# One hybrid RWKV and mLSTM layer with gated output and feed-forward

A Trainium2 kernel in Tile, and a series of changes to it. Each change is traced through the code, then its result is given.

In the first phase `emit_jobs` streams projection weights through two `wraw` slots, splits each into a high part on ScalarE and a low part on VectorE, and forms every projection product from three TensorE matmuls into PSUM; the RWKV block generators and the mLSTM heads hang on the jobs as `after` functions. The second phase runs 24 jobs that apply the gates, add the output projection to `xres` and collect sums of squares in `acc`. The feed-forward layer then computes its first matrix product for each of 16 weight pairs by seven products of combined quarter blocks, which `split1` and `prod` prepare and `ffn1_step` adds into `s1`, `u2`, `u4` and `c22`. `hidden` applies the squared ReLU, `ffn2_step` adds the second layer into `xres`, and `final` normalises and stores `yT`. Semaphores between engines follow from the tile accesses in code order, and tiles that share a tag share that tag's slots.

## The inputs

The reference program's inputs, by name, type and shape:

~~~text
x_prompt: float32 [1, 1024, 1024]
x_sample: float32 [8, 1, 1024]
state_rwkv_shift: float32 [1, 8, 1024]
state_rwkv_wkv: float32 [1, 8, 8, 64, 64]
state_mlstm_C: float32 [1, 8, 4, 128, 128]
state_mlstm_n: float32 [1, 8, 4, 128]
state_mlstm_m: float32 [1, 8, 4]
state_mlstm_conv: float32 [1, 8, 3, 512]
norm_mix_g: float32 [1, 1024]
w_in: float32 [1, 1024, 5384]
r_mu: float32 [1, 1792]
r_w0: float32 [1, 512]
r_w2: float32 [1, 64, 512]
r_a0: float32 [1, 512]
r_a2: float32 [1, 64, 512]
r_g2: float32 [1, 128, 512]
r_kk: float32 [1, 512]
r_ka: float32 [1, 512]
r_rk: float32 [1, 8, 64]
r_gn_w: float32 [1, 512]
r_gn_b: float32 [1, 512]
r_up: float32 [1, 512, 1024]
m_conv_w: float32 [1, 4, 512]
m_conv_b: float32 [1, 512]
m_wq: float32 [1, 4, 128, 128]
m_wk: float32 [1, 4, 128, 128]
m_i_b: float32 [1, 4]
m_f_b: float32 [1, 4]
m_gn_w: float32 [1, 512]
m_skip: float32 [1, 512]
m_up: float32 [1, 512, 1024]
gate_b: float32 [1, 2048]
w_out: float32 [1, 1024, 1024]
norm_ffn_g: float32 [1, 1024]
ffn_w1: float32 [1, 1024, 4096]
ffn_w2: float32 [1, 4096, 1024]
norm_final_g: float32 [1024]
~~~

## The kernel

This version passes the check below. Parts that the changes do not touch are left out, as marked.

~~~python
import math
from contextlib import ExitStack
import concourse.bass as bass
import concourse.tile as tile
from concourse import mybir
from concourse._compat import with_exitstack
F32 = mybir.dt.float32
F32R = mybir.dt.float32r
AF = mybir.ActivationFunctionType
ALU = mybir.AluOpType
PSUM = bass.MemoryType.PSUM
DRAM = bass.MemoryType.DRAM
D = 1024
T = 1024
NS = 8
NT = T + NS
NX = NT + NS
KD = D // 128
FF = 4 * D
RH, RD = 8, 64
MH, MD = 4, 128
C = 64
NB = 4
BT = NB * C
GN = 344
GROUPS = [(0, 344), (344, 688), (688, 1032)]
RGROUPS = [(0, 344), (344, 688), (688, 1040)]
KAPPA = math.exp(-0.5)
RMS_EPS = 1e-6
R_GN_EPS = 64e-5
M_GN_EPS = 1e-5
PCOLS = {}
_off = 0
for _n, _w in [("mu", 14), ("w0", 4), ("a0", 4), ("kk", 4), ("ka", 4), ("rk", 4), ("gnw", 4), ("gnb", 4),
               ("cw", 16), ("cb", 4), ("mgnw", 4), ("mskip", 4), ("gateb", 16), ("g1", 8), ("g2", 8), ("g3", 8),
               ("ib", 1), ("fb", 1)]:
    PCOLS[_n] = _off
    _off += _w
NPAR = _off
CCOLS = {}
_off = 0
for _n, _w in [("id", 128), ("mG", 128), ("l2", 64), ("l4", 64), ("l8", 64), ("l16", 64), ("l32", 64), ("m1", 64),
               ("i64", 64), ("ones64", 128), ("cm", 128), ("rst", BT)]:
    CCOLS[_n] = _off
    _off += _w
NCON = _off
def host_consts():
    import numpy as np
    c = np.zeros((128, NCON), np.float32)
    def put(name, a):
        c[: a.shape[0], CCOLS[name] : CCOLS[name] + a.shape[1]] = a
    p = np.arange(128)
    s = p % 64
    t = np.arange(64)
    put("id", np.eye(128))
    put("mG", np.concatenate([t[None] > s[:, None], t[None] >= s[:, None]], 1))
    for m in (2, 4, 8, 16, 32):
        put(f"l{m}", (s[:, None] // (2 * m) == t[None] // (2 * m)) & (s[:, None] // m == t[None] // m + 1))
    put("m1", (s[:, None] % 2 == 0) & (t[None] == s[:, None] + 1))
    put("i64", s[:, None] == t[None])
    put("ones64", p[:, None] // 64 == p[None] // 64)
    put("cm", np.where(p[None] >= p[:, None], 0.0, -1e30))
    r = np.ones((128, BT))
    r[:, ::C] = 0
    put("rst", r)
    return c
@with_exitstack
def hybrid_step(ctx: ExitStack, tc: tile.TileContext, I: dict, O: dict):
    nc = tc.nc
    V, S, G, PE = nc.vector, nc.scalar, nc.gpsimd, nc.tensor
    dma = nc.sync.dma_start
    cp = ctx.enter_context(tc.tile_pool(name="cp", bufs=1))
    xp = ctx.enter_context(tc.tile_pool(name="xp", bufs=1))
    wp = ctx.enter_context(tc.tile_pool(name="wp", bufs=2))
    dp = ctx.enter_context(tc.tile_pool(name="dp", bufs=1, space=DRAM))
    rctx = ExitStack()
    gp = rctx.enter_context(tc.tile_pool(name="gp", bufs=6))
    ps = rctx.enter_context(tc.tile_pool(name="ps", bufs=1, space=PSUM))
    rp = rctx.enter_context(tc.tile_pool(name="rp", bufs=1))
    con = rp.tile([128, NCON], F32, name="con")
    ones = cp.tile([128, 128], F32, name="ones")
    par = cp.tile([128, NPAR], F32, name="par")
    bias = cp.tile([128, 8], F32, name="bias")
    par2 = cp.tile([128, 18], F32, name="par2")
    xo = cp.tile([128, KD, 9], F32, name="xo")
    d_gate = dp.tile([16, 128, NT], F32, name="d_gate")
    d_yr = dp.tile([4, 128, NT], F32, name="d_yr")
    d_sp = dp.tile([6, NS, 512], F32, name="d_sp")
    d_sy = dp.tile([NS, 512], F32, name="d_sy")
    def P(name, i=0, rows=slice(0, 128)):
        c0 = PCOLS[name] + i
        return par[rows, c0 : c0 + 1]
    def K(name, w, rows=slice(0, 128)):
        c0 = CCOLS[name]
        return con[rows, c0 : c0 + w]
    ident = K("id", 128)
    def mm(out, lhsT, rhs, start, stop):
        PE.matmul(out, lhsT, rhs, start=start, stop=stop)
    def tt(out, a, b, op):
        V.tensor_tensor(out, a, b, op)
    def stt(out, a, s, b, op0, op1):
        V.scalar_tensor_tensor(out, a, s, b, op0, op1)
    def act(out, in_, f, **kw):
        return S.activation(out, in_, f, **kw)
    def log_exp_set(after=None):
        if after is None:
            S.preload_act_table_set("natural_log_exp_and_others")
            return
        with tc.issue_after(after.ins):
            S.preload_act_table_set("natural_log_exp_and_others")
    MUL, ADD, SUB, MAX, MIN = ALU.mult, ALU.add, ALU.subtract, ALU.max, ALU.min
    def bank(tag, name, bufs):
        return ps.tile([128, 512], F32, name=name, tag=tag, bufs=bufs)
    def bmain():
        return bank("mm", "psm", 2)
    def bb():
        return bank("b", "psb", 3)
    def bt():
        return bank("t", "pst", 1)
    def bs():
        return bank("s", "pss", 1)
    def by():
        return bank("y", "psy", 1)
    def gst(name, dt=F32):
        return gp.tile([128, 360], dt, name=name, tag="gst")
    dma(par[:], I["par"])
    G.memset(ones[:], 1.0)
    log_exp_set()
    for i, v in enumerate([RMS_EPS, R_GN_EPS, M_GN_EPS, 1.0, 10.0 * math.log(2.0)]):
        G.memset(bias[:, i : i + 1], v)
    B_RMS, B_RGN, B_MGN, B_ONE, B_KK = (bias[:, i : i + 1] for i in range(5))
    def wload(src):
        raw = wp.tile([128, KD, 128], F32, name="wraw", tag="wraw")
        dma(raw[:], src)
        return raw
    def wsplit(raw):
        hi = wp.tile([128, KD, 128], F32R, name="whi", tag="whi")
        lo = wp.tile([128, KD, 128], F32R, name="wlo", tag="wlo")
        act(hi[:], raw[:], AF.Copy)
        tt(lo[:], raw[:], hi[:].bitcast(F32), SUB)
        return hi, lo
    def mm3(pt, n, w, ks, acts, c0, first=True, last=True):
        hi, lo = w
        for i, (k, a) in enumerate(zip(ks, acts)):
            xh, xl = a
            f, l = first and i == 0, last and i == len(ks) - 1
            mm(pt[:, :n], hi[:, k, :], xh[:, c0 : c0 + n], f, False)
            mm(pt[:, :n], hi[:, k, :], xl[:, c0 : c0 + n], False, False)
            mm(pt[:, :n], lo[:, k, :], xh[:, c0 : c0 + n], False, l)
    def R(shape, name, tag=None, bufs=1, dt=F32):
        return rp.tile(shape, dt, name=name, tag=tag or name, bufs=bufs)
# ... lines 152 to 162 left out
    for k in range(KD):
        xh = xp.tile([128, NX], F32R, name=f"xh{k}", tag=f"x{2 * k}")
        xl = xp.tile([128, NX], F32R, name=f"xl{k}", tag=f"x{2 * k + 1}")
        xa.append((xh, xl))
    def rms_rstd(src, n, alloc):
        pt = bb()
        for k in range(KD):
            sq = alloc("sq")
            act(sq[:, :n], src(k), AF.Square)
            mm(pt[:, :n], ones[:], sq[:, :n], k == 0, k == KD - 1)
        rs = alloc("rs")
        act(rs[:, :n], pt[:, :n], AF.Ln, scale=1.0 / D, bias=B_RMS)
        act(rs[:, :n], rs[:, :n], AF.Exp, scale=-0.5)
        return rs
# ... lines 177 to 212 left out
    def evac_copy(dst, off=0):
        def f(g, pt):
            c0, c1 = GROUPS[g]
            act(dst[:, off + c0 : off + c1], pt[:, : c1 - c0], AF.Copy)
        return f
    def evac_gate(ti):
        def f(g, pt):
            c0, c1 = GROUPS[g]
            t = gst("gt")
            act(t[:, : c1 - c0], pt[:, : c1 - c0], AF.Identity, bias=P("gateb", ti))
            dma(d_gate[ti, :, c0:c1], t[:, : c1 - c0])
        return f
    def emit_jobs(js):
        n = len(js)
        raws, ws = {}, {}
        def load(i):
            if i < n and i not in raws:
                raws[i] = js[i]["load"]() if "load" in js[i] else wload(js[i]["src"])
        def split(i):
            if i < n and i not in ws:
                load(i)
                ws[i] = js[i]["split"](raws[i]) if "split" in js[i] else wsplit(raws[i])
        load(0)
        load(1)
        split(0)
        for i, j in enumerate(js):
            load(i + 2)
            split(i + 1)
            w = ws.pop(i)
            raws.pop(i)
            j["run"](w)
            for f in j.get("after", ()):
                f()
    def proj(src, groups, evac, after=(), **kw):
        def run(w):
            for g, (c0, c1) in enumerate(groups):
                pt = bmain()
                mm3(pt, c1 - c0, w, range(KD), xa, c0)
                evac(g, pt)
        return dict(src=src, run=run, after=list(after), **kw)
# ... lines 253 to 258 left out
    def lora_post():
        act(lw[0:64, :], lw[0:64, :], AF.Tanh)
        log_exp_set(act(sxg[:], sxg[:], AF.Sigmoid))
# ... lines 262 to 266 left out
    def rwkv_alloc(hp):
        rt[hp] = R([128, NT], "r", tag=["r", "xm"][hp % 2])
        kt_[hp] = R([128, NT], "k", tag=["k", "so"][hp % 2])
        vt_[hp] = R([128, NT], "v", bufs=2)
# ... lines 271 to 289 left out
    def rwkv_front(hp, q):
# ... lines 291 to 294 left out
        W = BT + NS
# ... lines 296 to 304 left out
        pk = bb()
        mm(pk[:, :n], K("ones64", 128), sq[:, :n], True, True)
        rn = R([128, W], "rnq")
        V.tensor_scalar_max(rn[:, :n], pk[:, :n], 1e-24)
        act(rn[:, :n], rn[:, :n], AF.Ln, scale=2.0 ** 20)
        act(rn[:, :n], rn[:, :n], AF.Exp, scale=-0.5, bias=B_KK)
        kk = rn
        stt(kk[:, :n], k[:, cs], P("kk", hp), rn[:, :n], MUL, MUL)
        k2 = R([128, W], "k2q")
        V.tensor_scalar(k2[:, :n], a, P("ka", hp), par2[:, 14 + hp : 15 + hp], MUL, ADD)
        tt(k2[:, :n], k2[:, :n], k[:, cs], MUL)
        nk = R([128, W], "nkq")
        stt(nk[:, :n], kk[:, :n], -1.0, a, MUL, MUL)
        rk = R([128, W], "sqq")
        stt(rk[:, :n], r[:, cs], P("rk", hp), k2[:, :n], MUL, MUL)
        pk2 = bb()
        mm(pk2[:, :n], K("ones64", 128), rk[:, :n], True, True)
        yb = R([128, W], "ybq", bufs=2)
        tt(yb[:, :n], v[:, cs], pk2[:, :n], MUL)
        if q == 3:
            e = slice(BT, BT + NS)
            act(spk[:, 0, hp, :], sg[:, e], AF.Exp, scale=-KAPPA)
            for i, src in enumerate([kk[:, e], nk[:, e], k2[:, e], r[:, T:NT], v[:, T:NT]]):
                G.tensor_copy(spk[:, i + 1, hp, :], src)
            G.tensor_copy(syb[:, hp, :], yb[:, e])
        c = R([128, BT], "cq")
        V.tensor_tensor_scan(c[:], K("rst", BT), sg[:, :BT], 0.0, MUL, ADD)
        c3 = c[:].rearrange("p (j t) -> p j t", j=NB)
        e1 = R([128, NB, 65], "e1q")
# ... lines 334 to 339 left out
        def v3(x):
            return x.rearrange("p (j t) -> p j t", j=NB)
        ar = R([128, NB, 2, 64], "ar", bufs=2)
        tt(ar[:, :, 0, :], v3(kk[:, :BT]), e1[:, :, 0:64], MUL)
        tt(ar[:, :, 1, :], v3(r[:, t0 : t0 + BT]), e1[:, :, 1:65], MUL)
        bk = R([128, NB, 2, 64], "bk")
        for h, (sb, sk) in ((0, (1, 0)), (1, (0, 1))):
            hr = slice(64 * h, 64 * h + 64)
            tt(bk[hr, :, sb, :], v3(nk[hr, :BT]), e2[hr], MUL)
            tt(bk[hr, :, sk, :], v3(k2[hr, :BT]), e2[hr], MUL)
        yield
        gt = R([128, NB, 2, 128], "gt", bufs=2)
        for h in (0, 1):
            hr = slice(64 * h, 64 * h + 64)
            pg = bb()
            pg3 = pg[:].rearrange("p (j c) -> p j c", j=NB)
            for j in range(NB):
                mm(pg3[:, j, :], bk[hr, j, :, :], ar[hr, j, :, :], True, True)
            tt(gt[:, :, h, :], pg3, K("mG", 128).unsqueeze(1).to_broadcast([128, NB, 128]), MUL)
        bkd = R([128, NB, 2, 64], "bkd")
        tt(bkd[:].rearrange("p j s t -> p j (s t)"), bk[:].rearrange("p j s t -> p j (s t)"),
           e1[:, :, 64:65].to_broadcast([128, NB, 128]), MUL)
        bkt = R([128, NB, 128], "bkt", bufs=2)
        pt = bb()
# ... lines 364 to 378 left out
        act(u[64:128, 1:NB, 1, :], pv3[64:128, 0 : NB - 1, 64:128], AF.Copy)
        if q < 3:
            act(un[64:128, 0, 1, :], pv3[64:128, NB - 1, 64:128], AF.Copy)
        if q == 0:
            pz = bb()
            mm(pz[64:128, 0:64], v[64:128, 0:64], K("i64", 64, slice(64, 128)), True, True)
            act(u[64:128, 0, 1, :], pz[64:128, 0:64], AF.Copy)
        tm = R([128, NB, 64], "tm")
        zt = R([128, NB, 64], "zt")
        yt = R([128, NB, 64], "yt")
        z6 = R([128, NB, 64], "z6", bufs=2)
        def bc(name):
            return K(name, 64).unsqueeze(1).to_broadcast([128, NB, 64])
        for h in (0, 1):
            hr = slice(64 - 64 * h, 128 - 64 * h)
            tt(zt[hr], gt[hr, :, h, 0:64], K("m1", 64, hr).unsqueeze(1).to_broadcast([64, NB, 64]), MUL)
        tt(zt[:], zt[:], bc("i64"), ADD)
        V.transpose(tm[:], zt[:])
        for m in (2, 4, 8, 16, 32):
            yield
            py = bt()
            py3 = py[:, 0:BT].rearrange("p (j c) -> p j c", j=NB)
            for j in range(NB):
                for h in (0, 1):
                    hr = slice(64 - 64 * h, 128 - 64 * h)
                    mm(py3[hr, j, :], gt[hr, j, h, 0:64], tm[hr, j, :], True, True)
            tt(yt[:], py3, bc(f"l{m}"), MUL)
            pq = bt()
            pq3 = pq[:, 0:BT].rearrange("p (j c) -> p j c", j=NB)
            for j in range(NB):
                for h in (0, 1):
                    hr = slice(64 - 64 * h, 128 - 64 * h)
                    if m < 32:
                        mm(pq3[hr, j, :], zt[hr, j, :], yt[hr, j, :], True, True)
                    else:
                        mm(pq3[hr, j, :], yt[hr, j, :], zt[hr, j, :], True, True)
            if m < 32:
                tt(tm[:], tm[:], pq3, ADD)
                V.transpose(zt[:], tm[:])
            else:
                tt(z6[:], zt[:], pq3, ADD)
        ctxs[hp, q] = (ar, gt, bkt, z6, ecl, yb)
    def rwkv_back(hp, q):
        v = vt_[hp]
        t0 = q * BT
        n = BT + (NS if q == 3 else 0)
        cs = slice(t0, t0 + n)
        lwg = lwt[hp]
        u = uv[hp, q]
        ar, gt, bkt, z6, ecl, yb = ctxs.pop((hp, q))
        pyy = by()
        yy = pyy[:, 0:BT].rearrange("p (j c) -> p j c", j=NB)
        s0 = S_st[hp]
        for j in range(NB):
            yield
            p3 = bs()
            for h in (0, 1):
                hr, ho = slice(64 * h, 64 * h + 64), slice(64 - 64 * h, 128 - 64 * h)
                mm(p3[ho, 0:64], ar[hr, j, 0, :], s0[hr, :], True, False)
            for h in (0, 1):
                hr, ho = slice(64 * h, 64 * h + 64), slice(64 - 64 * h, 128 - 64 * h)
                mm(p3[ho, 0:64], gt[hr, j, h, 0:64], u[hr, j, h, :], False, True)
            xs = R([128, 64], "xs", bufs=2)
            V.tensor_copy(xs[:], p3[:, 0:64])
# ... lines 443 to 447 left out
            for h in (0, 1):
                hr = slice(64 * h, 64 * h + 64)
                mm(p3[hr, 128:192], bkt[:, j, hr], u[:, j, h, :], True, True)
            s1 = R([128, 64], "S", tag=f"S{hp % 2}", bufs=2)
            stt(s1[:], s0[:], ecl[:, j : j + 1], p3[:, 128:192], MUL, ADD)
            for h in (0, 1):
                hr = slice(64 * h, 64 * h + 64)
                mm(yy[hr, j, :], s0[hr, :], ar[hr, j, 1, :], True, False)
            for h in (0, 1):
                hr = slice(64 * h, 64 * h + 64)
                mm(yy[hr, j, :], u[:, j, h, :], gt[:, j, h, 64:128], False, True)
            s0 = s1
        S_st[hp] = s0
        yield
        y = R([128, BT], "yq")
        act(y[:], pyy[:, 0:BT], AF.Copy)
        pm = bb()
        mm(pm[:, 0:BT], K("ones64", 128), y[:], True, True)
        stt(y[:], pm[:, 0:BT], -1.0 / RD, y[:], MUL, ADD)
        y2 = R([128, BT], "y2q")
        act(y2[:], y[:], AF.Square)
        pvv = bb()
        mm(pvv[:, 0:BT], K("ones64", 128), y2[:], True, True)
        act(y2[:], pvv[:, 0:BT], AF.Ln, scale=1.0 / RD, bias=B_RGN)
        act(y2[:], y2[:], AF.Exp, scale=-0.5)
        tt(y[:], y[:], y2[:], MUL)
        V.tensor_scalar(y[:], y[:], P("gnw", hp), P("gnb", hp), MUL, ADD)
        tt(y[:], y[:], yb[:, 0:BT], ADD)
        pgg = bb()
        mm(pgg[:, :n], lwg[:], sxg[:, cs], True, True)
        tt(v[:, t0 : t0 + BT], y[:], pgg[:, 0:BT], MUL)
        if q == 3:
            act(sgg[:, hp, :], pgg[:, BT : BT + NS], AF.Copy)
            dma(d_yr[hp, :, 0:T], v[:, 0:T])
            dma(O["pwkv"][hp], s0[:])
# ... lines 483 to 501 left out
        def bk_(i):
            return sv[:, i, :].unsqueeze(1).to_broadcast([128, 8, 64])
# ... lines 504 to 531 left out
        def f2(x):
            return x.rearrange("p h b -> p (h b)")
# ... lines 534 to 550 left out
    NH = 512
# ... lines 552 to 559 left out
    MA, MB = slice(0, 4), slice(32, 36)
    MC, MD_ = slice(64, 68), slice(96, 100)
    def mgate_load():
        raw = R([128, KD, 8], "wraw8")
        dma(raw[:], I["wg"])
        return raw
    def mgate_split(raw):
        hi = wp.tile([128, KD, 128], F32R, name="whi", tag="whi")
        lo = wp.tile([128, KD, 128], F32R, name="wlo", tag="wlo")
        G.memset(hi[:].bitcast(F32), 0.0)
        G.memset(lo[:].bitcast(F32), 0.0)
        for i in (0, 1):
            act(hi[:, :, 32 * i : 32 * i + 4], raw[:, :, 4 * i : 4 * i + 4], AF.Copy)
            tt(lo[:, :, 32 * i : 32 * i + 4], raw[:, :, 4 * i : 4 * i + 4], hi[:, :, 32 * i : 32 * i + 4].bitcast(F32), SUB)
        return hi, lo
    def mgate_evac(g, pt):
        c0, c1 = GROUPS[g]
        if g == 0:
            mst["rw1"] = R([128, NT], "rw1")
            mst["rows"] = R([128, T], "rows")
        act(mst["rw1"][MA, c0:c1], pt[MA, : c1 - c0], AF.Identity, bias=P("ib", 0, MA))
        act(mst["rw1"][MB, c0:c1], pt[MB, : c1 - c0], AF.Identity, bias=P("fb", 0, MB))
# ... lines 582 to 638 left out
    def mlstm_alloc(h):
        xm = R([128, 3 + NT], "xm")
        so = R([128, NT], "so", tag=["so", "v"][h % 2], bufs=1 + h % 2)
        vf = R([128, NT], "vf", tag=["vf", "v"][h % 2], bufs=1 + h % 2)
        xs = R([128, 4, NS], "xcs", bufs=2)
        wqk = R([128, 2, 128], "wqk", bufs=2)
        G.memset(xm[:, 0:3], 0.0)
        dma(xs[:, 0:3, :], I["conv0"][h])
        dma(wqk[:], I["wqk"][h])
        mst[h] = dict(xm=xm, so=so, vf=vf, xs=xs, wqk=wqk)
# ... lines 649 to 798 left out
    def gate(i):
        return proj(I["win"][26 + i], GROUPS, evac_gate(i))
    def rj(ti, get, after=()):
        def ev(g, pt):
            evs[ti](g, pt)
        evs = {}
        def run(w):
            evs[ti] = evac_shift(get(), ti)
            for g, (c0, c1) in enumerate(RGROUPS):
                pt = bmain()
                mm3(pt, c1 - c0, w, range(KD), xa, c0)
                evs[ti](g, pt)
        return dict(src=I["win"][ti], run=run, after=list(after))
    def mj(ti, get, off=0, after=()):
        def run(w):
            f = evac_copy(get(), off)
            for g, (c0, c1) in enumerate(GROUPS):
                pt = bmain()
                mm3(pt, c1 - c0, w, range(KD), xa, c0)
                f(g, pt)
        return dict(src=I["win"][ti], run=run, after=list(after))
    def run_gens(*gens):
        gens = list(gens)
        while gens:
            for g in list(gens):
                if next(g, gens) is gens:
                    gens.remove(g)
    def rkv(hp):
        return [rj(hp, lambda: (rwkv_alloc(hp), rt[hp])[1]), rj(4 + hp, lambda: kt_[hp]), rj(8 + hp, lambda: vt_[hp])]
    js = [rj(12, lambda: lw), rj(13, lambda: sxg, after=[lora_post])] + rkv(0)
    js.append(proj(None, GROUPS, mgate_evac, load=mgate_load, split=mgate_split, after=[mrows]))
    gi = 0
    blocks = [(hp, q) for hp in range(4) for q in range(4)]
    def step(i):
        def f():
            if i < len(blocks) and blocks[i][1] == 0:
                rwkv_pre(blocks[i][0])
            gens = []
            if i < len(blocks):
                gens.append(rwkv_front(*blocks[i]))
            if i > 0:
                gens.append(rwkv_back(*blocks[i - 1]))
            run_gens(*gens)
        return f
    for i, (hp, q) in enumerate(blocks):
        if q < 3:
            js.append(gate(gi))
            gi += 1
        js[-1]["after"].append(step(i))
        if hp < 3 and q > 0:
            js.append(rkv(hp + 1)[q - 1])
    js[-1]["after"].append(step(16))
    smp = rwkv_samples()
    js[-1]["after"].append(lambda: next(smp))
    for h in range(4):
        js.append(mj(14 + h, lambda h=h: (mlstm_alloc(h), mst[h]["xm"])[1], 3))
        if h == 0:
            js[-1]["after"].append(lambda: next(smp))
        js.append(mj(22 + h, lambda h=h: mst[h]["so"]))
        js.append(mj(18 + h, lambda h=h: mst[h]["vf"], after=[lambda h=h: mlstm_head(h)]))
        if h == 0:
            js[-1]["after"].append(lambda: next(smp, None))
    while gi < 16:
        js.append(gate(gi))
        gi += 1
    emit_jobs(js)
    ya = []
    for k in range(8):
# ... lines 867 to 871 left out
        yh = xp.tile([128, NX], F32R, name=f"yh{k}", tag=f"x{2 * k}")
        yl = xp.tile([128, NX], F32R, name=f"yl{k}", tag=f"x{2 * k + 1}")
        for c0, c1 in GROUPS:
            act(yh[:, c0:c1], src[:, c0:c1], AF.Copy)
            tt(yl[:, c0:c1], src[:, c0:c1], yh[:, c0:c1].bitcast(F32), SUB)
        ya.append((yh, yl))
    rctx.close()
    HT, QT = NT // 2, NT // 4
    lp = ctx.enter_context(tc.tile_pool(name="lp", bufs=1))
    pl = ctx.enter_context(tc.tile_pool(name="pl", bufs=1, space=PSUM))
    def slot(name, tag, shape=(128, 2, 2, QT), dt=F32R):
        return (xp if tag[0] == "x" else lp).tile(list(shape), dt, name=name, tag=tag)
    def tmp(name):
        return lp.tile([128, 2, QT], F32, name=name, tag="t", bufs=4)
    def bank2():
        return pl.tile([128, 2, 512], F32, name="bank", tag="bank", bufs=4)[:, :, 0:QT]
    def flat(a):
        return a.rearrange("p a b -> p (a b)")
    xres = [lp.tile([128, 2, 2, QT], F32, name=f"xres{k}") for k in range(KD)]
    ha = [[slot(f"ha{k}{i}", f"h{2 * k + i}") for i in (0, 1)] for k in range(KD)]
    acc = slot("acc", "acc", dt=F32)
    def mmq(pt, ss, wh, wl, xh, xl, first, last):
        for i, (w, x) in enumerate(((wh, xh), (wl, xh), (wh, xl))):
            for s in ss:
                mm(pt[:, s], w, x(s), first and i == 0, last and i == 2)
    def up_run(m):
        def run(w):
            wh, wl = w
            for h in (0, 1):
                gs = []
                for i in (0, 1):
                    t = tmp("gl")
                    dma(flat(t[:]), d_gate[8 * i + m, :, HT * h : HT * h + HT])
                    act(t[:], t[:], AF.Sigmoid)
                    gs.append(t)
                for i in (0, 1):
                    pt = bank2()
                    for k in range(4 * i, 4 * i + 4):
                        xh, xl = [lambda s, a=a: a[:, HT * h + QT * s : HT * h + QT * s + QT] for a in ya[k]]
                        mmq(pt, (0, 1), wh[:, k, :], wl[:, k, :], xh, xl, k % 4 == 0, k % 4 == 3)
                    tt(gs[i][:], pt, gs[i][:], MUL)
                a, b = gs
                tt(a[:], a[:], b[:], ADD)
                hh, hl = ha[m]
                act(hh[:, :, h], a[:], AF.Copy)
                tt(hl[:, :, h], a[:], hh[:, :, h].bitcast(F32), SUB)
        return run
    def add_sq(sq, m, s):
        if m == 0:
            a = act(acc[:, s], xres[m][:, :, s], AF.Square)
            if s == 0:
                log_exp_set(a)
        else:
            act(sq, xres[m][:, :, s], AF.Square)
            tt(acc[:, s], acc[:, s], sq, ADD)
    def rstd_of(s):
        pt = bank2()
        for h in (0, 1):
            mm(pt[:, h], ones[:], acc[:, s, h], True, True)
        rs = acc[:, s]
        act(rs, pt, AF.Ln, scale=1.0 / D, bias=B_RMS)
        act(rs, rs, AF.Exp, scale=-0.5)
        return rs
    def out_run(m, s):
        def run(w):
            wh, wl = w
            pt = bank2()
            for k in range(KD):
                xh, xl = [lambda h, a=a: a[:, s, h] for a in ha[k]]
                mmq(pt, (0, 1), wh[:, k, :], wl[:, k, :], xh, xl, k == 0, k == KD - 1)
            tt(xres[m][:, :, s], xres[m][:, :, s], pt, ADD)
            add_sq(tmp("sq")[:], m, s)
        return run
    NP = 7
    cmb = {}
    def comb_slots():
        for c in range(4):
            for k in range(4):
                cmb[c, k] = slot(f"cmb{c}{k}", f"x{4 * c + k}")
        for c in range(4, NP):
            for k in range(4):
                i = 4 * (c - 4) + k
                cmb[c, k] = ha[i // 2][i % 2]
    def hi_lo(c, k, s, src):
        t = cmb[c, k]
        act(t[:, s, 0], src, AF.Copy)
        tt(t[:, s, 1], src, t[:, s, 0].bitcast(F32), SUB)
    def norm2(s, raw):
        rs = rstd_of(s)
        b = {}
        def hn(k, i, j):
            if (k, i) not in b:
                b[k, i] = raw(2 * k + i)
            kt = k + 4 * i
            stt(b[k, i][:, j], xres[kt][:, j, s], P("g2", kt), rs[:, j], MUL, MUL)
        def sub(o, x, y, op=SUB, e=G):
            e.tensor_tensor(o, x, y, op)
        def prod(p, k):
            if p == 0:
                hn(k, 0, 0)
                hn(k, 0, 1)
            elif p == 1:
                hn(k, 1, 1)
            elif p == 2:
                hn(k, 1, 0)
            b11, b12 = (b[k, 0][:, j] for j in (0, 1))
            b21, b22 = (b[k, 1][:, j] for j in (0, 1)) if p > 0 else (None, None)
            if p == 1:
                sub(b12, b22, b12)
                sub(b11, b12, b11, ADD, V)
            elif p == 3:
                sub(b21, b21, b11)
                sub(b11, b22, b11)
            hi_lo(p, k, s, (b11, b11, b21, b11, b12, b21, b22)[p])
        for i in range(4 * NP):
            p, k = (i % NP, i // NP) if s == 0 else (i // 4, i % 4)
            if i % 2 == 0:
                yield
            prod(p, k)
    nw = [0]
    def wtile(src, at=None):
        if at is None:
            t = wp.tile([128, 2, 4, 128], F32R, name="wc", tag=("whi", "wlo")[nw[0] % 2])
            nw[0] += 1
            at = t[:, 0], t[:, 1]
        hi, lo = at
        if src.shape[2] != 128:
            hi, lo = [x.rearrange("p (k m) c -> p k (m c)", k=2) for x in at]
        act(hi, src, AF.Copy)
        tt(lo, src, hi.bitcast(F32), SUB)
        return at
    raws = {}
    def load1(i):
        if i < 16:
            for j in (0, 1):
                raws[i, j] = wp.tile([128, KD, 128], F32, name="wraw", tag="wraw")
                dma(raws[i, j][:], I["w1"][2 * i + j])
    def load2(i):
        raws[i] = slot("w2r", "w2r", [128, 2, D], F32)
        dma(raws[i][:], I["w2"][i])
    def split1(i, p, at=None):
        ra, rb = raws[i, 0], raws[i, 1]
        a11, a12, a21, a22 = ra[:, 0:4], ra[:, 4:8], rb[:, 0:4], rb[:, 4:8]
        if p == 1:
            tt(a21, a21, a22, ADD)
            tt(a11, a21, a11, SUB)
        elif p == 4:
            tt(a21, a22, a11, SUB)
        elif p == 6:
            tt(a12, a12, a11, SUB)
        return wtile((a11, a11, a12, a21, a21, a22, a12)[p], at)
    def split2(i, g):
        return wtile(raws[i][:, :, 256 * g : 256 * g + 256])
    hid = []
    def hidden(c, m, h):
        act(c, c, AF.Relu)
        act(c, c, AF.Square)
        act(hid[m][0][:, h], c, AF.Copy)
        tt(hid[m][1][:, h], c, hid[m][0][:, h].bitcast(F32), SUB)
    cst = {}
    def ffn1_step(i, p, t, ss=(0, 1)):
        pt = bank2()
        for k in range(4):
            xh, xl = [lambda s, j=j: cmb[p, k][:, s, j] for j in (0, 1)]
            mmq(pt, ss, t[0][:, k], t[1][:, k], xh, xl, k == 0, k == 3)
        sl = slice(ss[0], ss[-1] + 1)
        def new(key):
            if (i, key) not in cst:
                cst[i, key] = tmp(key)
            return cst[i, key]
        def plus(key, to=None):
            tt(new(to or key)[:, sl], new(key)[:, sl], pt[:, sl], ADD)
        if p == 0:
            act(new("s1")[:, sl], pt[:, sl], AF.Copy)
        elif p == 1:
            plus("s1", "u2")
        elif p == 2:
            plus("s1")
        elif p == 3:
            plus("u2", "u4")
        elif p == 4:
            plus("u2")
            plus("u4", "c22")
        elif p == 5:
            plus("u2")
        else:
            plus("u4")
        out = {2: ("s1", 0, 0), 4: ("c22", 1, 1), 5: ("u2", 1, 0), 6: ("u4", 0, 1)}.get(p)
        if out and ss[-1] == 1:
            hidden(new(out[0])[:], *out[1:])
    def ffn2_step(ms, h, t, ss=(0, 1), then=None):
        pts = [bank2() for m in ms]
        sl = slice(ss[0], ss[-1] + 1)
        for k in (0, 1):
            xh, xl = [lambda s, j=j: hid[k][j][:, h, s] for j in (0, 1)]
            for m, pt in zip(ms, pts):
                c = 2 * k + m % 2
                mmq(pt, ss, t[0][:, c], t[1][:, c], xh, xl, k == 0, k == 1)
        for m, pt in zip(ms, pts):
            tt(xres[m][:, h, sl], xres[m][:, h, sl], pt[:, sl], ADD)
            if then:
                then(m)
    js = [dict(src=I["wup"][m], run=up_run(m)) for m in range(8)]
    js += [dict(src=I["wout"][m], run=out_run(m, s)) for s in (0, 1) for m in range(8)]
    gen = []
    def n2(n=1):
        if not gen:
            comb_slots()
            gen.append(norm2(0, lambda i: tmp("hn")))
        for _ in range(n):
            next(gen[0], None)
    for k in range(KD):
        js[k]["after"] = [lambda k=k: dma(xres[k][:].rearrange("p h s t -> p (h s t)"), I["xT"][:, k, 0:NT])]
    for i in range(16, 23):
        js[i]["after"] = [lambda: n2(3)]
    wf = []
    def first_weights():
        t = slot("w00", "w2r", [128, 4, 4, 128])
        wf.extend(split1(0, p, (t[:, 2 * p], t[:, 2 * p + 1])) for p in (0, 1))
        wf.extend(split1(0, p) for p in (2, 3))
    js[21]["after"].append(lambda: load1(0))
    js[22]["after"].append(first_weights)
    emit_jobs(js)
    n2(30)
    for p in range(3):
        ffn1_step(0, p, wf[p], (0,))
    hr = [slot("hraw", f"h{12 + i}", dt=F32) for i in range(4)]
    g1 = norm2(1, lambda i: hr[i // 2][:, i % 2])
    for _ in range(5):
        next(g1)
    wf.extend(split1(0, p) for p in (4, 5))
    for p in range(3, NP - 1):
        next(g1)
        ffn1_step(0, p, wf[p], (0,))
        next(g1)
    for _ in g1:
        pass
    hid.extend([slot(f"hid{m}{j}", f"h{12 + 2 * m + j}") for j in (0, 1)] for m in (0, 1))
    for p in range(NP - 1):
        ffn1_step(0, p, wf[p], (1,))
    ffn1_step(0, NP - 1, split1(0, NP - 1))
    wts = {}
    seq = [(i, j) for i in range(16) for j in range(11)]
    def want(q):
        if q < len(seq) and q not in wts:
            i, j = seq[q]
            if j == 0 and (i, 0) not in raws:
                load1(i)
            wts[q] = split1(i, j) if j < 7 else split2(i, j - 7)
    for i in range(16):
        load2(i)
        for p in range(NP if i else 0):
            q = 11 * i + p
            for n in range(1, 4):
                want(q + n)
            ffn1_step(i, p, wts.pop(q))
        load1(i + 1)
        q = 11 * i + NP
        if i < 15:
            for g in (0, 2):
# ... lines 1132 to 1136 left out
    parts = [(0, (0, 1)), (1, (0,)), (1, (1,))]
    def final(a, h, ss):
        sl = slice(ss[0], ss[-1] + 1)
        pt = bank2()
        for s in ss:
            mm(pt[:, s], ones[:], a[:, s], True, True)
        act(a[:, sl], pt[:, sl], AF.Ln, scale=1.0 / D, bias=B_RMS)
        act(a[:, sl], a[:, sl], AF.Exp, scale=-0.5)
        c0 = HT * h + QT * ss[0]
        for k in range(KD):
            x = xres[k][:, h, sl]
            if k < {0: 6, 1: 3, 2: 0}[parts.index((h, ss))]:
                act(x, x, AF.Copy, scale=P("g3", k))
                G.tensor_tensor(x, x, a[:, sl], MUL)
            else:
                stt(x, x, P("g3", k), a[:, sl], MUL, MUL)
            dma(O["yT"][k, :, c0 : c0 + QT * len(ss)], flat(xres[k][:, h, sl]))
            if k % 2:
                yield
    gens = []
    for i, (h, ss) in enumerate(parts):
        sl = slice(ss[0], ss[-1] + 1)
        na = slot("acc2", f"h{2 * i}", [128, 2, QT], F32)
        def sq_sum(m):
            if m == 0:
                act(na[:, sl], xres[m][:, h, sl], AF.Square)
            else:
                sq = tmp("sq")
                act(sq[:, sl], xres[m][:, h, sl], AF.Square)
                tt(na[:, sl], na[:, sl], sq[:, sl], ADD)
        for m in (0, 2, 4, 6):
            want(q + min(3, m // 2 + 2))
            ffn2_step((m, m + 1), h, wts[q + m // 2], ss, sq_sum)
            for g in gens:
                if m > 0:
                    next(g, None)
        gens.append(final(na, h, ss))
    for g in gens:
        for _ in g:
            pass
_IN = ["xT", "par", "con", "win", "wg", "lora", "rg2", "wqk", "wup", "wout", "w1", "w2", "s_wkv", "C0", "n0", "m0", "conv0"]
_OUT = {"yT": (8, 128, NT), "xo": (128, 8, 9), "pwkv": (4, 128, 64), "swkv": (64, 64, 64), "pC": (4, 128, 128), "pn": (4, 128, 1),
        "pm": (4, 1), "pconv": (4, 128, 3), "sC": (4, 128, 8, 128), "sn": (4, 128, 8), "sm": (4, 8), "sconv": (4, 128, 3, 8)}
def lay_out(inp):
# ... lines 1181 to 1185 left out
    par = np.zeros((128, NPAR), np.float32)
    def put(name, a):
        a = a.reshape(-1, 128).T
        par[:, PCOLS[name] : PCOLS[name] + a.shape[1]] = a
    for name, src in [("mu", "r_mu"), ("w0", "r_w0"), ("a0", "r_a0"), ("kk", "r_kk"), ("ka", "r_ka"), ("rk", "r_rk"), ("gnw", "r_gn_w"),
                      ("gnb", "r_gn_b"), ("cw", "m_conv_w"), ("cb", "m_conv_b"), ("mgnw", "m_gn_w"), ("mskip", "m_skip"),
                      ("gateb", "gate_b"), ("g1", "norm_mix_g"), ("g2", "norm_ffn_g")]:
        put(name, w[src])
    put("g3", f["norm_final_g"])
    par[0:4, PCOLS["ib"]] = w["m_i_b"]
    par[32:36, PCOLS["fb"]] = w["m_f_b"]
    out["par"] = par
    out["con"] = host_consts()
    def tiles(a):
        k, c = a.shape
        return a.reshape(k // 128, 128, c // 128, 128).transpose(2, 1, 0, 3)
# ... lines 1202 to 1238 left out
def kernel(**inputs):
    import concourse.bacc as _bacc
    from concourse.bass_utils import run_bass_kernel_spmd as _run
    nc = _bacc.Bacc("TRN2", target_bir_lowering=False, num_devices=1)
    arrays = lay_out(inputs)
    I = {k: nc.dram_tensor(f"in_{k}", a.shape, F32, kind="ExternalInput").ap() for k, a in arrays.items()}
    O = {k: nc.dram_tensor(f"out_{k}", s, F32, kind="ExternalOutput").ap() for k, s in _OUT.items()}
    with tile.TileContext(nc) as tc:
        hybrid_step(tc, I, O)
    r = _run(nc, [{f"in_{k}": a for k, a in arrays.items()}], core_ids=[0]).results[0]
    return gather({k: r[f"out_{k}"] for k in _OUT})
~~~

## The check

Each version is built for the chip and then run in the instruction-level simulator with its race detector on. The run must end, and the outputs must be finite and agree with the reference within bounds. A version can fail by a data race (a PSUM bank conflict among them), a semaphore race, a deadlock, NaN or inf, wrong values, a read of memory that it has not written, or a refusal by the build. The simulator fills memory that was never written with NaN and refuses most reads of bytes that still belong to an earlier tile. Tile gives a tile its slot at its first write; tiles of one tag take their slots in the order in which the code first writes them, while other ready work may be reordered; a deadlock over slots is found when the kernel is built.

## Change 1, to the kernel above

~~~diff
--- before.py
+++ after.py
@@ -978,7 +978,7 @@
             b21, b22 = (b[k, 1][:, j] for j in (0, 1)) if p > 0 else (None, None)
             if p == 1:
                 sub(b12, b22, b12)
-                sub(b11, b12, b11, ADD, V)
+                sub(b11, b12, b11, ADD)
             elif p == 3:
                 sub(b21, b21, b11)
                 sub(b11, b22, b11)
@@ -1100,16 +1100,18 @@
     for _ in range(5):
         next(g1)
     wf.extend(split1(0, p) for p in (4, 5))
-    for p in range(3, NP - 1):
+    for p in range(3, NP):
         next(g1)
+        if p == 4:
+            t = slot("w06", "acc", [128, 2, 4, 128])
+            wf.append(split1(0, 6, (t[:, 0], t[:, 1])))
         ffn1_step(0, p, wf[p], (0,))
         next(g1)
     for _ in g1:
         pass
     hid.extend([slot(f"hid{m}{j}", f"h{12 + 2 * m + j}") for j in (0, 1)] for m in (0, 1))
-    for p in range(NP - 1):
+    for p in range(NP):
         ffn1_step(0, p, wf[p], (1,))
-    ffn1_step(0, NP - 1, split1(0, NP - 1))
     wts = {}
     seq = [(i, j) for i in range(16) for j in range(11)]
     def want(q):
~~~

The change moves the second p == 1 operation of norm2 from V to G, builds the seventh first-layer weight early as w06 under tag acc, and runs product 6 per column half like the others. Two things are to be checked: whether every read of rs in acc precedes the first write of w06, and whether each half of u4 receives product 6 exactly once.

`rs` is `acc[:, s]`, and after `rstd_of` only `hn` reads it, at products 0, 1 and 2. For s == 1 the generator walks `(i // 4, i % 4)` and yields before every even i, so n calls of `next(g1)` emit the steps i < 2(n - 1). Five calls precede the loop; the trip p == 3 makes the sixth and seventh and so emits i = 8 to 11, which is all of product 2. The eighth call precedes `slot("w06", "acc", ...)`. Every reader of the single `acc` slot therefore stands before w06's first write, and none needs w06. The loop brings the calls to 13, below the 14 yields.

`split1(0, 6, ...)` runs once, when `wf` holds six entries, so it becomes `wf[6]`. The first loop adds product 6 to `u4[:, 0:1]`, and `range(NP)` in the second adds it to `u4[:, 1:2]`, each once. `hidden` needs `ss[-1] == 1`, so it follows both additions. The operation moved to G names only tiles of the SBUF pool `lp`, which GpSimd can access.

Verdict: it passes the check.

Result: the version passed the check.

## Change 2, to the kernel above

~~~diff
--- before.py
+++ after.py
@@ -1100,8 +1100,11 @@
     for _ in range(5):
         next(g1)
     wf.extend(split1(0, p) for p in (4, 5))
-    for p in range(3, NP - 1):
+    for p in range(3, NP):
         next(g1)
+        if p == 4:
+            t = slot("w06", "acc", [128, 2, 4, 128])
+            wf.append(split1(0, 6, (t[:, 0], t[:, 1])))
         ffn1_step(0, p, wf[p], (0,))
         next(g1)
     for _ in g1:
~~~

The change extends the first-half loop to product 6, with its weight built early as w06 under tag acc, and leaves the later ffn1_step(0, NP - 1, split1(0, NP - 1)) as printed. Two things are to be checked: whether w06 takes its slot only after the last read of rs in acc, and whether u4 and a12 each receive product 6's update exactly once.

`acc` has one slot, and its last readers are the `hn` calls of product 2 for s == 1. Five calls of `next(g1)` before the loop and two in the trip p == 3 emit steps i = 0 to 11, which include all of them. w06 is created in the trip p == 4, after the eighth call, so it takes the slot behind those reads. This place holds.

`split1(0, 6, ...)` executes `tt(a12, a12, a11, SUB)` in place. With S2 for the A21 + A22 - A11 that p == 1 left in `a11`, `a12` becomes A12 - S2, and the first loop adds product 6 to `u4[:, 0:1]`. The retained `ffn1_step(0, NP - 1, split1(0, NP - 1))` calls `split1(0, 6)` again on the same raw tile, so `a12` becomes A12 - 2·S2. Its default `ss=(0, 1)` then adds this wrong product to both halves of `u4`.

Half 0 has received product 6 and a wrong second one; half 1 has received only the wrong one. `hidden` reads `u4` as `("u4", 0, 1)`, so for i = 0 columns 516 to 1031 of the hidden layer are wrong, and with them those columns of `yT`.

Verdict: it gives wrong values.

Result: the version gave wrong values.

~~~text
output 0 (1, 1024, 1024): relative error 4.606e-01 (under 2e-2 is asked for); farthest at (0, 520, 954): -6.880744934082031 for 4.168300151824951
output 1 (8, 1, 1024): relative error 3.140e-01 (under 2e-2 is asked for); farthest at (6, 0, 917): 2.924851655960083 for -0.6338309049606323
output 2 (1, 1, 1024): relative error 4.979e-08 (under 2e-2 is asked for); farthest at (0, 0, 13): 2.065378189086914 for 2.065377950668335
output 3 (1, 1, 8, 64, 64): relative error 4.507e-05 (under 2e-2 is asked for); farthest at (0, 0, 7, 34, 54): 1.4909584522247314 for 1.4903645515441895
output 4 (1, 1, 4, 128, 128): relative error 3.243e-06 (under 2e-2 is asked for); farthest at (0, 0, 1, 119, 101): -3.2710323333740234 for -3.271066665649414
[cut]
~~~

## Change 3, on top of change 1

This one passes the check and is taken as given; a later change starts from it.

~~~diff
--- before.py
+++ after.py
@@ -964,8 +964,8 @@
                 b[k, i] = raw(2 * k + i)
             kt = k + 4 * i
             stt(b[k, i][:, j], xres[kt][:, j, s], P("g2", kt), rs[:, j], MUL, MUL)
-        def sub(o, x, y, op=SUB, e=G):
-            e.tensor_tensor(o, x, y, op)
+        def sub(o, x, y, op=SUB):
+            G.tensor_tensor(o, x, y, op)
         def prod(p, k):
             if p == 0:
                 hn(k, 0, 0)
~~~

## Change 4, on top of change 3

~~~diff
--- before.py
+++ after.py
@@ -1082,14 +1082,14 @@
             next(gen[0], None)
     for k in range(KD):
         js[k]["after"] = [lambda k=k: dma(xres[k][:].rearrange("p h s t -> p (h s t)"), I["xT"][:, k, 0:NT])]
-    for i in range(16, 23):
-        js[i]["after"] = [lambda: n2(3)]
+    for i in range(7):
+        js[16 + i]["after"] = [lambda: n2(3)]
     wf = []
     def first_weights():
         t = slot("w00", "w2r", [128, 4, 4, 128])
         wf.extend(split1(0, p, (t[:, 2 * p], t[:, 2 * p + 1])) for p in (0, 1))
         wf.extend(split1(0, p) for p in (2, 3))
-    js[21]["after"].append(lambda: load1(0))
+    js[20]["after"].append(lambda: load1(0))
     js[22]["after"].append(first_weights)
     emit_jobs(js)
     n2(30)
~~~

The change rewrites the loop that attaches n2(3) to seven jobs with a shifted index, and attaches load1(0) to js[20] instead of js[21]. Two things are to be checked: whether js[16] through js[22] each hold their after list before anything is appended, and whether the two wraw slots can serve load1(0) and the remaining emit_jobs loads in the order of their first writes.

`js[16 + i]` for i in `range(7)` names jobs 16 to 22, and each gets its new list before the `append` calls on js[20] and js[22]. This place holds.

Tag `wraw` has two slots, first written in code order. `emit_jobs` calls `load(i + 2)` at the top of trip i, so job 23's raw is loaded at the top of trip 21. `load1(0)` now ends trip 20, so its two tiles come first and take the slots that the splits of jobs 21 and 22 free. `rb` is held until `split1(0, 5)` reads `a22`, and `ra` until `split1(0, 6)` reads `a12`.

`split1(0, 5)` writes a `wlo` tile, and that first write stands behind the `wlo` of job 23, which `split(23)` fills from job 23's raw. `split1(0, 6)` needs the `acc` slot, whose readers need job 23's square. Job 23's load thus waits for slots that only its own successors free. `load2(0)` waits as well: w00 in `w2r` is still to be read with `ss = (1,)`, which needs `norm2(1)` and so job 23. The build cannot serve the slots.

Verdict: it deadlocks.

Result: the version deadlocked.

~~~text
DeadlockException: Deadlock detected!
Tile w2r_12797 (needed by I-12798, InstDMACopy from kernel.py::1011) is waiting for a slot of tag 'w2r' (without tag= or offset=, a tile's tag is its name) of pool 'lp' (bufs=1); all of that tag's slots are held by w00_12401.
Tile wraw_12285 (needed by I-12286, InstDMACopy from kernel.py::134) is waiting for a slot of tag 'wraw' (without tag= or offset=, a tile's tag is its name) of pool 'wp' (bufs=2); all of that tag's slots are held by wraw_12281, wraw_12283.
If the tiles on a line above must be live at the same time, raise bufs= for their tag or give some of them another tag.
  line 1248, in kernel: with tile.TileContext(nc) as tc:
~~~

## Change 5, to the kernel above

~~~diff
--- before.py
+++ after.py
@@ -1015,7 +1015,7 @@
         if p == 1:
             tt(a21, a21, a22, ADD)
             tt(a11, a21, a11, SUB)
-        elif p == 4:
+        elif p == 3:
             tt(a21, a22, a11, SUB)
         elif p == 6:
             tt(a12, a12, a11, SUB)
~~~

The change makes split1 overwrite a21 with a22 minus a11 at p == 3 instead of at p == 4. Two things are to be checked: whether the a21 that wtile converts at p == 3 is the weight combination that cmb[3, k] must multiply, and whether the a21 converted at p == 4 is the one that cmb[4, k] must multiply.

`p == 1` leaves A21 + A22 in `a21` and S2 = A21 + A22 - A11 in `a11`. `prod` stores B12 - B11 in `cmb[3, k]`, and the partner of that term is A21 + A22, exactly what `a21` holds before p == 3. The changed branch now executes `tt(a21, a22, a11, SUB)` before `wtile` at p == 3, so `a21` becomes A22 - S2 = A11 - A21. Product 3 is therefore (A11 - A21)(B12 - B11) instead of (A21 + A22)(B12 - B11).

At p == 4 no branch applies, and `a21` still holds A11 - A21. `cmb[4, k]` is B22 - B12, whose partner is A11 - A21, so product 4 is right and this place holds.

Product 3 enters `u4` through `plus("u2", "u4")`, and `c22` is built from `u4`. `s1` and `u2` do not contain it. The `out` table sends `c22` to `(1, 1)` and `u4` to `(0, 1)`, so for all 16 values of i both hidden tiles are wrong in column half 1, columns 516 to 1031. `ffn2_step` carries them into `xres` and `yT`.

Verdict: it gives wrong values.

Result: the version gave wrong values.

~~~text
output 0 (1, 1024, 1024): relative error 7.927e-01 (under 2e-2 is asked for); farthest at (0, 845, 108): -4.912542343139648 for 10.661130905151367
output 1 (8, 1, 1024): relative error 1.120e+00 (under 2e-2 is asked for); farthest at (4, 0, 1009): 5.632081031799316 for -6.5854997634887695
output 2 (1, 1, 1024): relative error 4.979e-08 (under 2e-2 is asked for); farthest at (0, 0, 13): 2.065378189086914 for 2.065377950668335
output 3 (1, 1, 8, 64, 64): relative error 4.507e-05 (under 2e-2 is asked for); farthest at (0, 0, 7, 34, 54): 1.4909584522247314 for 1.4903645515441895
output 4 (1, 1, 4, 128, 128): relative error 3.243e-06 (under 2e-2 is asked for); farthest at (0, 0, 1, 119, 101): -3.2710323333740234 for -3.271066665649414
[cut]
~~~

## Change 6, to the kernel above

~~~diff
--- before.py
+++ after.py
@@ -39,8 +39,8 @@
 NPAR = _off
 CCOLS = {}
 _off = 0
-for _n, _w in [("id", 128), ("mG", 128), ("l2", 64), ("l4", 64), ("l8", 64), ("l16", 64), ("l32", 64), ("m1", 64),
-               ("i64", 64), ("ones64", 128), ("cm", 128), ("rst", BT)]:
+for _n, _w in [("id", 128), ("mG", 128), ("l8", 64), ("l16", 64), ("l32", 64), ("b8", 64), ("i8", 8),
+               ("r0", 1), ("i64", 64), ("ones64", 128), ("cm", 128), ("rst", BT)]:
     CCOLS[_n] = _off
     _off += _w
 NCON = _off
@@ -54,9 +54,11 @@
     t = np.arange(64)
     put("id", np.eye(128))
     put("mG", np.concatenate([t[None] > s[:, None], t[None] >= s[:, None]], 1))
-    for m in (2, 4, 8, 16, 32):
+    for m in (8, 16, 32):
         put(f"l{m}", (s[:, None] // (2 * m) == t[None] // (2 * m)) & (s[:, None] // m == t[None] // m + 1))
-    put("m1", (s[:, None] % 2 == 0) & (t[None] == s[:, None] + 1))
+    put("b8", s[:, None] // 8 == t[None] // 8)
+    put("i8", s[:, None] % 8 == t[None, :8])
+    put("r0", s[:, None] % 8 == 0)
     put("i64", s[:, None] == t[None])
     put("ones64", p[:, None] // 64 == p[None] // 64)
     put("cm", np.where(p[None] >= p[:, None], 0.0, -1e30))
@@ -391,10 +393,22 @@
             return K(name, 64).unsqueeze(1).to_broadcast([128, NB, 64])
         for h in (0, 1):
             hr = slice(64 - 64 * h, 128 - 64 * h)
-            tt(zt[hr], gt[hr, :, h, 0:64], K("m1", 64, hr).unsqueeze(1).to_broadcast([64, NB, 64]), MUL)
-        tt(zt[:], zt[:], bc("i64"), ADD)
+            tt(zt[hr], gt[hr, :, h, 0:64], K("b8", 64, hr).unsqueeze(1).to_broadcast([64, NB, 64]), MUL)
+        u8 = R([128, NB, 8], "u8")
+        z8 = R([128, NB, 8], "z8")
+        t8 = R([128, NB, 8], "t8")
+        ub = R([128, 6, NB, 8], "ub")
+        V.tensor_reduce(u8[:], zt[:].rearrange("p j (b c) -> p j c b", c=8), mybir.AxisListType.X, ADD)
+        for i in range(6):
+            V.stream_shuffle(ub[:, i], u8[:], [8 * (p // 8) + i + 1 for p in range(32)])
+        stt(z8[:], u8[:], K("r0", 1), K("i8", 8).unsqueeze(1).to_broadcast([128, NB, 8]), MUL, ADD)
+        for i in range(6):
+            tt(t8[:], ub[:, i], z8[:, :, i + 1 : i + 2].to_broadcast([128, NB, 8]), MUL)
+            tt(z8[:], z8[:], t8[:], ADD)
+        tt(zt[:].rearrange("p j (b c) -> p j b c", c=8), z8[:].unsqueeze(2).to_broadcast([128, NB, 8, 8]),
+           K("b8", 64).rearrange("p (b c) -> p b c", c=8).unsqueeze(1).to_broadcast([128, NB, 8, 8]), MUL)
         V.transpose(tm[:], zt[:])
-        for m in (2, 4, 8, 16, 32):
+        for m in (8, 16, 32):
             yield
             py = bt()
             py3 = py[:, 0:BT].rearrange("p (j c) -> p j c", j=NB)
~~~

The change replaces the m = 2 and m = 4 levels in rwkv_front with a row-by-row inversion of 8x8 diagonal blocks in compact form, using tensor_reduce, stream_shuffle and new constants. Two things are to be checked: whether the z8 recurrence reads only finished columns and the matching ub rows, and whether zt and tm enter the m = 8 level as the inverted blocks and their transpose.

`mG` makes the first 64 columns of `gt` strictly upper; call its 8x8 diagonal block N. After the `b8` mask each row has one such block, so the `tensor_reduce` over b leaves N[s, c] in `u8`, nonzero only for c > s. The shuffle mask `8 * (p // 8) + i + 1` puts row i + 1 of a partition's own block in `ub[:, i]`. The inverse Z of I - N obeys Z = I + Z·N. `stt` starts `z8` with the identity plus, through `r0`, the term of row 0. Step i adds Z[s, i + 1]·N[i + 1, c], which changes only columns c > i + 1, so the column it reads is finished. Row 7 of N is zero, so six steps suffice, and `t8` is complete before `z8` is written.

The last `tt` writes all 64 columns of `zt` on 128 partitions, with zeros outside the blocks. Every 8x8 block lies inside one 32x32 block, so `V.transpose` gives `tm` the transposed inverses. That is the state the m = 4 level handed to m = 8. `run_gens` accepts the smaller number of yields.

Verdict: it passes the check.

Result: the version passed the check.

## Change 7, on top of change 1

~~~diff
--- before.py
+++ after.py
@@ -978,7 +978,7 @@
             b21, b22 = (b[k, 1][:, j] for j in (0, 1)) if p > 0 else (None, None)
             if p == 1:
                 sub(b12, b22, b12)
-                sub(b11, b12, b11, ADD)
+                sub(b11, b12, b11, ADD, V)
             elif p == 3:
                 sub(b21, b21, b11)
                 sub(b11, b22, b11)
~~~

The change issues the p == 1 addition into b11 in norm2 on V instead of G, leaving the preceding subtraction into b12 on G. Two things are to be checked: whether V's addition reads b12 only after G has written it, and whether b11 is overwritten only after hi_lo for product 0 has read it.

`sub(b12, b22, b12)` keeps the default `e=G`, and the next line now issues `V.tensor_tensor(b11, b12, b11, ADD)`. The two engines share no queue, so program order alone would not order them. Both accesses name `b[k, 0]`, which lies in a tile of `lp`; the framework records G's write and V's read of `b12` and makes V wait on G's completion. V's two SBUF inputs both start at partition 0, so the quadrant hazard on the Trainium skill's "VectorE: DVE Perf Modes" page does not arise.

`hi_lo(0, k, s, b11)` reads `b11` twice: `act` on S and `tt` on V. For s == 0 the steps take p as `i % NP`, and for s == 1 as `i // 4`; in both orders product 0 of a given k is emitted before product 1. The write of `b11` is thus a recorded write after both reads and waits for S as well. `hi_lo(1, ...)` and the G operations of p == 3 are emitted later and wait for V's result.

The value in `b11` stays B22 - B12 + B11, whichever engine adds it.

Verdict: it passes the check.

Result: the version passed the check.
